# A change to a kernel

A Trainium2 kernel in raw Bass. Each change is traced through the code before it is run; then its result is given, and at the end why.

## The inputs

From the reference program:

~~~python
D_MODEL = 2048
BATCH = 1
SEQ = 256
DEPTH = 2
HEAD_DIM = 128
N_MIX_HEADS = D_MODEL // HEAD_DIM
A_HEADS = N_MIX_HEADS // 4
B_HEADS = (N_MIX_HEADS - A_HEADS) // 2
C_HEADS = N_MIX_HEADS - A_HEADS - B_HEADS
C_KV_HEADS = 2
A_KEY_DIM = 128
A_CHUNK = 16
DILATED_PATTERNS = ((128, 1), (512, 4), (2048, 16))
C_WINDOW = 128
BLOCK = 128
ROPE_THETA = 500000.0
ROPE_DIM = HEAD_DIM // 4
D_FF = 5632
CONV_WIDTH = 3
LN_EPS = 1e-5
ALPHA = (2 * DEPTH) ** 0.25
BETA = (8 * DEPTH) ** -0.25
A_KEY_WIDTH = A_HEADS * A_KEY_DIM
A_WIDTH = A_HEADS * HEAD_DIM
B_WIDTH = B_HEADS * HEAD_DIM
C_WIDTH = C_HEADS * HEAD_DIM
C_KV_WIDTH = C_KV_HEADS * HEAD_DIM
MIX_WIDTH = A_WIDTH + B_WIDTH + C_WIDTH
PROJ_SIZES = (A_KEY_WIDTH, A_KEY_WIDTH, A_WIDTH, A_WIDTH,
              B_WIDTH, B_WIDTH, B_WIDTH,
              C_WIDTH, C_KV_WIDTH, C_KV_WIDTH)
VALUE_BLOCKS = (2, 6, 9)
IN_WIDTH = sum(PROJ_SIZES)
kernel_name = "hybrid_hgrn2_dilated_swa_sink_convffn"
def setup_inputs(seed: int = 0) -> dict:
    key = jax.random.key(seed)
    ks = jax.random.split(key, 24)
    f32 = jnp.float32
    x = jax.random.normal(ks[0], (BATCH, SEQ, D_MODEL), f32)
    blocks = []
    for j, size in enumerate(PROJ_SIZES):
        w = jax.random.normal(ks[1 + j], (DEPTH, D_MODEL, size), f32) * D_MODEL ** -0.5
        if j in VALUE_BLOCKS:
            w = w * BETA
        blocks.append(w)
    w_in = jnp.concatenate(blocks, axis=-1)
    lb_logits = jax.random.normal(ks[11], (DEPTH, A_KEY_WIDTH), f32)
    a_norm_w = 1.0 + 0.02 * jax.random.normal(ks[12], (DEPTH, HEAD_DIM), f32)
    c_sinks = jax.random.normal(ks[13], (DEPTH, C_HEADS), f32)
    w_out = jax.random.normal(ks[14], (DEPTH, MIX_WIDTH, D_MODEL), f32) * (MIX_WIDTH ** -0.5) * BETA
    ln1_g = 1.0 + 0.02 * jax.random.normal(ks[15], (DEPTH, D_MODEL), f32)
    ln1_b = 0.02 * jax.random.normal(ks[16], (DEPTH, D_MODEL), f32)
    w_gate = jax.random.normal(ks[17], (DEPTH, D_MODEL, D_FF), f32) * D_MODEL ** -0.5
    w_up = jax.random.normal(ks[18], (DEPTH, D_MODEL, D_FF), f32) * (D_MODEL ** -0.5) * BETA
    conv_w = jax.random.normal(ks[19], (DEPTH, CONV_WIDTH, D_FF), f32) * CONV_WIDTH ** -0.5
    conv_b = 0.02 * jax.random.normal(ks[20], (DEPTH, D_FF), f32)
    w_down = jax.random.normal(ks[21], (DEPTH, D_FF, D_MODEL), f32) * (D_FF ** -0.5) * BETA
    ln2_g = 1.0 + 0.02 * jax.random.normal(ks[22], (DEPTH, D_MODEL), f32)
    ln2_b = 0.02 * jax.random.normal(ks[23], (DEPTH, D_MODEL), f32)
    return {"x": x, "w_in": w_in, "lb_logits": lb_logits, "a_norm_w": a_norm_w, "c_sinks": c_sinks,
            "w_out": w_out, "ln1_g": ln1_g, "ln1_b": ln1_b, "w_gate": w_gate, "w_up": w_up,
            "conv_w": conv_w, "conv_b": conv_b, "w_down": w_down, "ln2_g": ln2_g, "ln2_b": ln2_b}
def setup_inputs(seed=0):
    import zlib
    import numpy as np
    out = dict(_drawn_inputs(seed))
    spreads = {}
    factors = {'lb_logits': 5.882, 'a_norm_w': 23.48, 'c_sinks': 31.86, 'conv_b': 8.0}
    for name, (base, spread) in spreads.items():
        noise = np.random.default_rng([zlib.crc32(name.encode()), seed]).standard_normal(out[name].shape)
        drawn = base * np.exp(spread * noise) if base else spread * noise
        out[name] = __import__('jax').numpy.asarray(drawn.astype(out[name].dtype))
    for name, factor in factors.items():
        out[name] = (out[name] * factor).astype(out[name].dtype)
    return out
~~~

## The kernel

This version passes the check below. Parts that the changes do not touch are left out, as marked.

~~~python
import itertools
import math
from contextlib import ExitStack
import concourse.bass as bass
import numpy as np
from concourse import mybir
D_MODEL, SEQ, DEPTH, HEAD, D_FF, TAPS = 2048, 256, 2, 128, 5632, 3
A_HEADS, B_HEADS, C_HEADS, C_KV = 4, 6, 6, 2
PATTERNS, C_WINDOW = ((128, 1), (512, 4), (2048, 16)), 128
IN_WIDTH = (4 * A_HEADS + 3 * B_HEADS + C_HEADS + 2 * C_KV) * HEAD
ROPE_THETA, ROPE = 500000.0, HEAD // 4
EPS = 1e-5
ALPHA = (2 * DEPTH) ** 0.25
SCALE = HEAD ** -0.5
NEG = -1e30
P = 128
TT = SEQ // P
KT = D_MODEL // P
FT = D_FF // P
CW = 512
GK = 2
GC = KT // GK
GD = FT // GK
RING = 6
NC_IN, NC_OUT, NC_FF = IN_WIDTH // CW, D_MODEL // CW, D_FF // CW
BASE_OUT = NC_IN * GC
OUT_SETS_AT = (96, 99, 102)
OUT_SETS = len(OUT_SETS_AT)
OUT_STEP = (94, *OUT_SETS_AT[1:])
OUT_FORM_STEP = (62, 68, 74)
OUT_LENGTHS = (GC, GC - OUT_SETS, GC - OUT_SETS, GC)
OUT_STARTS = [BASE_OUT + sum(OUT_LENGTHS[:c]) for c in range(NC_OUT)]
OUT_ENDS = [OUT_STARTS[c] + OUT_LENGTHS[c] for c in range(NC_OUT)]
BASE_FFN = OUT_ENDS[-1]
BASE_DOWN = BASE_FFN + 2 * NC_FF * GC
SETS_AT = ((8, 12, 16, 20, 24, 28), (40, 43, 46, 49, 52, 54))
SETS = [(half, i) for half in range(2) for i in range(len(SETS_AT[half]))]
SET_AFTER = [SETS_AT[half][i] for half, i in SETS]
SET_LOAD = [-1] + SET_AFTER[:-1]
HALF_GROUPS = [2 * (GD - len(a)) for a in SETS_AT]
DOWN = sum(HALF_GROUPS)
DOWN_ENDS = [HALF_GROUPS[0] // 2, HALF_GROUPS[0], HALF_GROUPS[0] + HALF_GROUPS[1] // 2, DOWN]
PREPARED = len(SETS_AT[0])
FORM_STEP = [a - 1 for a in SET_AFTER]
SUM_STEP = SET_AFTER
LOW_STEP = [a + 1 - half for (half, i), a in zip(SETS, SET_AFTER)]
PRODUCTS = ("A12", "S4", "A11", "S3", "S1", "S2", "A22")
FACTORS = ("B21", "B22", "B11", "T3", "T1", "T2", "T4")
PER_SET = len(FACTORS)
SLOT = {"T1": 0, "B11": 1, "B12": 2, "T3": 2, "B21": 3, "B22": 4, "T2": 5, "T4": 6}
RUNS = ((3, 5), (0, 3), (5, 7))
RUN_OF = [next(r for r, (lo, hi) in enumerate(RUNS) if lo <= SLOT[name] < hi) for name in FACTORS]
LAST_READ = (4, 2)
TARGET = (0, 2, 4, 7, 5, 6, 1)
GROUPS = BASE_DOWN + DOWN
def down_group(n):
    c = next(c for c in range(NC_OUT) if n < DOWN_ENDS[c])
    first = (0, *DOWN_ENDS)[c]
    return c, n - first, n - first + len(SETS_AT[c // 2])
def ring_slot(layer, n):
    return (layer * GROUPS + n) % RING
def ring_fill(layer, n):
    return (layer * GROUPS + n) // RING + 1
LAG = 3
SKEW = 5
X_PIECES = (14, 16, 18, 20)
WARM = 2
AHEAD = 2
NORM_STEPS = 4
HALVED = 2
HW = CW // 2
AFF = 4
PRE = RING - SKEW
F_CHUNK, Q_CHUNK, I_CHUNK, G_CHUNK = 1, 0, 2, 3
ORDER = [F_CHUNK, Q_CHUNK] + list(range(4, NC_IN - 2)) + [NC_IN - 1, NC_IN - 2, I_CHUNK, G_CHUNK]
QB0 = 4 * A_HEADS
VB0 = QB0 + 2 * B_HEADS
QC0 = VB0 + B_HEADS
VC0 = QC0 + C_HEADS + C_KV
def qk_slot(block):
    if QB0 <= block < VB0:
        return block - QB0
    if QC0 <= block < VC0:
        return 2 * B_HEADS + block - QC0
    return None
def chunk_blocks(chunk):
    return range(4 * chunk, 4 * chunk + 4)
def parts(chunk):
    runs = []
    for name, b0, b1 in (("staged", 0, VB0), ("vB", VB0, QC0), ("staged", QC0, VC0), ("vC", VC0, 4 * NC_IN)):
        lo, hi = max(b0, 4 * chunk), min(b1, 4 * chunk + 4)
        if lo < hi:
            runs.append((name, lo, hi))
    return runs
def rope_blocks(chunk):
    return [b - 4 * chunk for b in chunk_blocks(chunk) if qk_slot(b) is not None]
def turned_pairs(chunk):
    if chunk in (F_CHUNK, Q_CHUNK):
        return [0, 1]
    return sorted({b // 2 for b in rope_blocks(chunk)})
LEVELS = 8
LEVEL_COLS = P + (LEVELS - 1) * P // 2
N_HEADS = B_HEADS + C_HEADS
MIX_ORDER = [2, 3, 4, 5, 6, 7, 0, 1]
def out_group(p):
    c = next(c for c in range(NC_OUT) if p < OUT_ENDS[c])
    j = p - OUT_STARTS[c]
    return c, j, MIX_ORDER[j + GC - OUT_LENGTHS[c]]
WHEN = {}
TURN_LATE = 4
for i, chunk in enumerate(ORDER):
    WHEN["evac", i] = GC * i + 7
    if turned_pairs(chunk):
        WHEN["turn", i] = GC * (i + 1) + 3 + (i == TURN_LATE)
for n in range(LEVELS + 1):
    WHEN["level", n] = 21 + 3 * n
for k, at in enumerate([46, 49, 52, 56, 59, 62, 68, 71, 76, 78, 80, 82]):
    WHEN["score", k], WHEN["finish", k], WHEN["flip", k], WHEN["value", k] = at, at + 1, at + 3, at + 5
WHEN["mirror", 0] = 81
WHEN["hout", 0], WHEN["hsquare", 0], WHEN["hscale", 0] = 84, 85, 86
WHEN["hgate", 0], WHEN["hturn", 0] = 88, 90
for n in range(GC):
    WHEN["mixsplit", n] = BASE_OUT - 4 + n + (n >= GC - 2)
WHEN["yevac", 0] = OUT_ENDS[0] - 1
KINDS = ["evac", "turn", "level", "mirror", "hout", "hsquare", "hscale", "flip", "value", "finish", "score",
         "hgate", "hturn", "mixsplit", "yevac"]
STEPS = {}
for (kind, k), at in sorted(WHEN.items(), key=lambda w: (w[1], KINDS.index(w[0][0]), w[0][1])):
    STEPS.setdefault(at, []).append((kind, k))
POOL_STEPS = {}
for (kind, k), at in sorted(WHEN.items(), key=lambda w: w[1] - 3.1 * (w[0][0] == "level")):
    if kind in ("level", "evac"):
        POOL_STEPS.setdefault(at - 3 * (kind == "level"), []).append((kind, k))
TURNS = [i for i in range(len(ORDER)) if ("turn", i) in WHEN]
ROPES = [i for i in TURNS if rope_blocks(ORDER[i])]
B_TURN = max(i for i in TURNS if chunk_blocks(ORDER[i])[0] < VB0 and rope_blocks(ORDER[i]))
C_TURN = ORDER.index(NC_IN - 1)
C_TURN_LAST = ORDER.index(NC_IN - 2)
C_EARLY = 4 * (NC_IN - 2) - QC0
I_AT, G_AT = ORDER.index(I_CHUNK), ORDER.index(G_CHUNK)
V_FIRST = {max(chunk_blocks(chunk)[0], VB0) - VB0: i for i, chunk in enumerate(ORDER)
           if any(VB0 <= b < QC0 for b in chunk_blocks(chunk))}
def in_banks(i):
    return (0, 1) if i % 2 == 0 else (2, 3)
def out_banks(c):
    return in_banks(c + 1)
def spare_bank(which):
    return (out_banks, in_banks)[which](NC_OUT - 2)[1]
def bank_uses():
    uses = [[("xturn", 0)] for _ in range(8)]
    for p in range(BASE_FFN):
        if p < BASE_OUT and p % GC == 0:
            for b in in_banks(p // GC):
                uses[b].append(("proj", p // GC))
        if p in OUT_STARTS:
            for b in out_banks(OUT_STARTS.index(p)):
                uses[b].append(("out", OUT_STARTS.index(p)))
        if p == OUT_SETS_AT[0]:
            for b in (4, 5, 6, 7):
                uses[b].append(("oprod", 0))
        for kind, k in STEPS.get(p, ()):
            banks = {"turn": None, "level": (6, 7) if k == 0 else (6 + k % 2,), "score": (6 + k % 2,),
                     "flip": (4,), "value": (5,), "hout": (6, 7), "mirror": (7,), "hturn": (4, 5)}.get(kind, ())
            if kind == "turn":
                banks = [4 + pair for pair in turned_pairs(ORDER[k])]
            for b in banks:
                uses[b].append((kind, k))
    uses[spare_bank(0)].append(("half", 0))
    for b in range(8):
        uses[b].append(("xturn", 1))
    for c in range(NC_OUT):
        for b in in_banks(c):
            uses[b].append(("down", c))
    for half in range(2):
        for b in (4, 5, 6, 7):
            uses[b].append(("prod", half))
    uses[spare_bank(1)].append(("half", 1))
    return uses
USES = bank_uses()
FULL = [[u for u in bank if u[0] not in ("proj", "out", "down", "half", "prod", "oprod")] for bank in USES]
PAR_LN = (2 * KT, 0)
PAR_CONV = 4 * KT
PAR_COLS = 4 * KT + (TAPS + 1) * FT
ACT_LINKS, FFN_LINKS = 8, 8 * NC_FF
LB_AT = GC + 1
PIECES = TT * NC_OUT
AFFINE_AT = GC + 1
TAIL_CHUNK = NC_FF - (2 * D_MODEL * 4) // (4 * 2 * SEQ * 4)
PAIRS = 2 * NC_FF
POOL_PIECE = NC_OUT - 1
GB_AT, GB_STEP = 61, 2
GAIN_BANKS, BIAS_BANKS = (4, 5, 6), (7, 0, 1)
ROWS_AT = 128
MASKS = 16 * 3
def program(nc, x, x_t, w_in, lb_t, a_norm_w, c_sinks, w_out, ln1_g, ln1_b, w_gate, w_up, par_t,
            w_down, ln2_g, ln2_b, c_ident, c_flip, c_bias, c_level, c_rope, out):
    F32, F32R, U8 = mybir.dt.float32, mybir.dt.float32r, mybir.dt.uint8
    ACT, ALU, AX = mybir.ActivationFunctionType, mybir.AluOpType, mybir.AxisListType
    ctx = ExitStack()
    with ctx:
        def sb(name, shape, dt=F32):
            return ctx.enter_context(nc.sbuf_tensor(name, shape, dt))
        def sem(name):
            return ctx.enter_context(nc.semaphore(name))
        raw_at = (nc.sbuf_base + 31) // 32 * 32
        raw = sb("raw", [P, RING, GK, CW])
        wlo = nc.alloc_sbuf_tensor_at("wlo", [P, RING, GK, CW], F32R, offset=raw_at)
        whi = sb("whi", [P, RING, GK, CW], F32R)
        xT_at = (nc.sbuf_base + 31) // 32 * 32
        xT = sb("xT", [P, KT, 2, SEQ], F32R)
        sraw = nc.alloc_sbuf_tensor_at("sraw", [P, 7, CW], F32, offset=xT_at)
        slo = nc.alloc_sbuf_tensor_at("slo", [P, 7, CW], F32R, offset=xT_at)
        shi = nc.alloc_sbuf_tensor_at("shi", [P, 7, CW], F32R, offset=xT_at + 7 * CW * 4)
        hsum = nc.alloc_sbuf_tensor_at("hsum", [P, GK, SEQ], F32, offset=xT_at + 14 * CW * 4)
        hform = nc.alloc_sbuf_tensor_at("hform", [P, 4, P], F32, offset=xT_at + 15 * CW * 4)
        xres = sb("xres", [P, TT, D_MODEL])
        mix_at = (nc.sbuf_base + 31) // 32 * 32
        mix = sb("mix", [P, KT, SEQ])
        forms = nc.alloc_sbuf_tensor_at("forms", [P, KT, 2, P], F32R, offset=mix_at)
        flat = mix[:, :, :].rearrange("p k s -> p (k s)")
        lnb2 = flat.rearrange("p (a d) -> p a d", a=2)
        fsum = flat[:, 0:1024].rearrange("p (q m s) -> p q m s", q=2, m=2)
        fconv = flat[:, 1024:2048].rearrange("p (q m s) -> p q m s", q=2, m=2)
        fsilu = flat[:, 2048:3072].rearrange("p (q m s) -> p q m s", q=2, m=2)
        ident = sb("ident", [P, P])
        parT = sb("parT", [P, PAR_COLS])
        conv = parT[:, PAR_CONV:].rearrange("p (a f) -> p a f", f=FT)
        parC = sb("parC", [P, TAPS + 1, 4])
        rope = sb("rope", [P, 2, TT, ROPE])
        sinks = sb("sinks", [P, N_HEADS])
        lbw = sb("lbw", [P, 6, DEPTH, A_HEADS])
        lbc = sb("lbc", [P, 2, 1, A_HEADS])
        stats = sb("stats", [P, TT, NC_OUT + 1, 6])
        mv = sb("mv", [P, TT, 2])
        lns = sb("lns", [P, 3, TT])
        hd = sb("hd", [P, 2, 5, TT])
        hs = sb("hs", [P, 4, TT * A_HEADS])
        anorm = sb("anorm", [P, HEAD])
        spare = sb("spare", [P, 10 + LEVELS])
        eps = sb("eps", [P, 1])
        here = (nc.sbuf_base + 31) // 32 * 32
        arena_base = here + (ROWS_AT - here) % 1024
        ctx.enter_context(nc.sbuf_tensor("arena", [P, (arena_base - here) // 4 + FT * 2 * SEQ], F32))
        hT = nc.alloc_sbuf_tensor_at("hT", [P, FT, 2, SEQ], F32R, offset=arena_base)
        forms_end = nc.alloc_sbuf_tensor_at("forms_end", [P, 3, 2, P], F32R, offset=arena_base + FT * 2 * SEQ * 4)
        lnb1 = nc.alloc_sbuf_tensor_at("lnb1", [P, 2, D_MODEL], F32,
                                       offset=arena_base + FT * 2 * SEQ * 4 - 2 * D_MODEL * 4)
        place = [arena_base]
        def at(name, shape, dt=F32, size=4):
            t = nc.alloc_sbuf_tensor_at(name, shape, dt, offset=place[0])
            place[0] += int(np.prod(shape[1:])) * size
            assert place[0] <= arena_base + FT * 2 * SEQ * 4, place[0] - arena_base
            return t
        oforms = [nc.alloc_sbuf_tensor_at(f"oforms{k}", [P, 4, 2, P], F32R, offset=arena_base + (0, 4096, 16384)[k])
                  for k in range(OUT_SETS)]
        qT = at("qT", [P, A_HEADS, SEQ])
        kT = at("kT", [P, A_HEADS, SEQ])
        pre = at("pre", [P, A_HEADS, SEQ])
        suf = at("suf", [P, A_HEADS, SEQ])
        assert place[0] == arena_base + 16384
        ql = at("ql", [P, A_HEADS, SEQ])
        kl = at("kl", [P, A_HEADS, P])
        att = at("att", [P, A_HEADS * TT, P])
        att01 = at("att01", [P, A_HEADS, P])
        iA = at("iA", [P, TT, CW])
        gA = at("gA", [P, TT, CW])
        out_at = place[0]
        qkT = at("qkT", [P, 2 * B_HEADS + C_HEADS + C_KV, SEQ])
        vB = at("vB", [P, TT, B_HEADS * HEAD])
        vC = at("vC", [P, TT, C_KV * HEAD])
        assert place[0] - out_at == 14 * CW * 4
        oraw = nc.alloc_sbuf_tensor_at("oraw", [P, 7, CW], F32, offset=out_at)
        olo = nc.alloc_sbuf_tensor_at("olo", [P, 7, CW], F32R, offset=out_at)
        ohi = nc.alloc_sbuf_tensor_at("ohi", [P, 7, CW], F32R, offset=out_at + 7 * CW * 4)
        staged = at("staged", [P, 2, TT, CW])
        prob = at("prob", [P, 2, 3 * P])
        probT = at("probT", [P, 2, 3 * P])
        bias = at("bias", [P, 2, 3 * P])
        level = at("level", [P, TT, LEVEL_COLS], U8, 1)
        flip = at("flip", [P, P])
        iM = at("iM", [P, CW])
        ropetmp = at("ropetmp", [P, TT, 4 * ROPE])
        aff = qkT[:, 0:2 * AFF, :].rearrange("p (i k) s -> p i k s", i=AFF)
        osb = pre[:, :, :].rearrange("p h s -> p (h s)").rearrange("p (t c) -> p t c", t=TT)
        osq = suf[:, :, :].rearrange("p h s -> p (h s)").rearrange("p (t c) -> p t c", t=TT)
        heads = lambda m: m.rearrange("p t (h c) -> p (t h) c", c=HEAD)
        keys = (slice(0, P), slice(P, 3 * P))
        ps = ctx.enter_context(nc.psum_tensor("ps", [P, 8, CW], F32))
        raw_in = [sem(f"raw_in{s}") for s in range(RING)]
        hi_done, lo_done, pe_used = sem("hi_done"), sem("lo_done"), sem("pe_used")
        psum_full = [sem(f"psum_full{b}") for b in range(8)]
        psum_free = [sem(f"psum_free{b}") for b in range(8)]
        x_in, xres_in = [sem(f"x_in{b}") for b in range(GC)], sem("xres_in")
        const_in, rope_in, lb_in = sem("const_in"), sem("rope_in"), sem("lb_in")
        masks_in, params_in, small_in = sem("masks_in"), sem("params_in"), sem("small_in")
        ln1_in, ln2_in = sem("ln1_in"), sem("ln2_in")
        spare_set, warm_set = sem("spare_set"), sem("warm_set")
        half_in, half_hi, half_lo = sem("half_in"), sem("half_hi"), sem("half_lo")
        half_x_in, first_xhi, first_x = sem("half_x_in"), sem("first_xhi"), sem("first_x")
        lb_max, lb_exp = sem("lb_max"), sem("lb_exp")
        xhi_done, x_ready, natural = sem("xhi_done"), sem("x_ready"), sem("natural")
        scaled = sem("scaled")
        aff_half, half_xhi, half_x = sem("aff_half"), sem("half_xhi"), sem("half_x")
        rope_done, f_ready, qk_ready = sem("rope_done"), sem("f_ready"), sem("qk_ready")
        max_done, exp_done, prob_done = sem("max_done"), sem("exp_done"), sem("prob_done")
        ovar_done, ostd_done, gate_done, o_gated = (sem("ovar_done"), sem("ostd_done"), sem("gate_done"),
                                                    sem("o_gated"))
        ln_var, ln_std, ln_done = sem("ln_var"), sem("ln_std"), sem("ln_done")
        half_done, conv_done, silu_done = sem("half_done"), sem("conv_done"), sem("silu_done")
        h_full, h_hi, h_done = sem("h_full"), sem("h_hi"), sem("h_done")
        act_link, dve_link, pool_link, ffn_link = (sem("act_link"), sem("dve_link"), sem("pool_link"),
                                                   sem("ffn_link"))
        taps_done, centred = sem("taps_done"), [sem(f"centred{t}") for t in range(TT)]
        half_tile = sem("half_tile")
        first_tile, ln_scale, ln_act = sem("first_tile"), sem("ln_scale"), sem("ln_act")
        pool_fin, z_done, gb_ready = sem("pool_fin"), sem("z_done"), sem("gb_ready")
        set_in = [sem(f"set_in{kk}") for kk in range(GK)]
        set_sums, set_hi, set_lo, set_used = sem("set_sums"), sem("set_hi"), sem("set_lo"), sem("set_used")
        hsum_done, hform_done, hform_hi, hform_lo = (sem("hsum_done"), sem("hform_done"), sem("hform_hi"),
                                                     sem("hform_lo"))
        oset_in = [sem(f"oset_in{kk}") for kk in range(GK)]
        oset_sums, oset_hi, oset_lo, oset_used = (sem("oset_sums"), sem("oset_hi"), sem("oset_lo"),
                                                  sem("oset_used"))
        oform_done, oform_hi, oform_lo = sem("oform_done"), sem("oform_hi"), sem("oform_lo")
        fin_done, out_done, first_rows = sem("fin_done"), sem("out_done"), sem("first_rows")
        CREDIT = RING
        def wait_full(eng, layer, bank, use):
            eng.wait_ge(psum_full[bank], layer * len(FULL[bank]) + (FULL[bank].index(use) + 1))
        def wait_free(pe, layer, bank, use):
            pe.wait_ge(psum_free[bank], layer * len(USES[bank]) + (USES[bank].index(use) + 1))
        def wait_read(eng, layer, bank, use):
            eng.wait_ge(psum_free[bank], layer * len(USES[bank]) + (USES[bank].index(use) + 2))
        def wait_groups(eng, layer, n):
            eng.wait_ge(pe_used, layer * GROUPS + (n + CREDIT))
        def naturals(layer, which):
            return PIECES * (2 * layer + which)
        def carry_wait(eng, n):
            if eng is nc.vector:
                eng.memset(spare[:, n:n + 1], 0.0)
            else:
                eng.tensor_tensor(spare[:, n:n + 1], spare[:, 0:1], spare[:, 0:1], ALU.add)
        class Link:
            def __init__(self, eng, semaphore):
                self.eng, self.sem, self.base, self.n = eng, semaphore, 0, 0
            def __call__(self, ins):
                self.n += 1
                ins.then_inc(self.sem, 1)
                self.eng.wait_ge(self.sem, self.base + self.n)
        def set_count(layer, k):
            return layer * len(SETS) + k + 1
        def pair_count(layer, pair):
            return layer * PREPARED + pair + 1
        def third_form(pair):
            if pair < len(SETS_AT[1]):
                return hT[:, GK * pair, :, P:SEQ]
            return forms[:, KT - 1, :, :]
        def three_forms(pair):
            if 3 * pair + 3 <= KT:
                return forms[:, 3 * pair:3 * pair + 3, :, :]
            return forms_end[:, :, :, :]
        def operand(pair, name):
            if name == "S3":
                return third_form(pair)
            if name in ("S1", "S2", "S4"):
                return three_forms(pair)[:, ("S1", "S2", "S4").index(name), :, :]
            t, kk = int(name[1]) - 1, int(name[2]) - 1
            return hT[:, GK * pair + kk, :, t * P:(t + 1) * P]
        def oset_count(layer, k):
            return layer * OUT_SETS + k + 1
        def out_operand(k, name):
            if name[0] == "S":
                return oforms[k][:, ("S1", "S2", "S4", "S3").index(name), :, :]
            t, kk = int(name[1]) - 1, int(name[2]) - 1
            return xT[:, GK * MIX_ORDER[k] + kk, :, t * P:(t + 1) * P]
        def x_quarter(c):
            return x[:, :, c * CW:(c + 1) * CW].rearrange("b (t p) d -> p (b t) d", p=P)
        block = ctx.enter_context(nc.Block())
        @block.sync
        def _(sp):
            def load(w, layer, moving, n, row, col):
                s = ring_slot(layer, moving + n)
                wait_groups(sp, layer, moving + n + 1 - RING)
                if row == 0:
                    sp.sem_inc(first_rows, 1)
                src = w[bass.ds(layer, 1), row * P:(row + GK) * P, bass.ds(col, CW)]
                sp.dma_start(raw[:, s, :, :], src.rearrange("l (k p) n -> p (l k) n", p=P)).then_inc(raw_in[s], 16)
            for layer in range(DEPTH):
# ... lines 388 to 420 left out
                for c in range(0, NC_FF):
                    for half, w in enumerate((w_gate, w_up)):
                        for j in range(GC):
                            load(w, layer, c * (2 * GC), BASE_FFN + half * GC + j, j * GK, c * CW)
                for n in range(DOWN):
                    c, _, pair = down_group(n)
                    load(w_down, layer, 0, BASE_DOWN + n, pair * GK, c * CW)
# ... lines 428 to 459 left out
            def row(a, layer):
                return a[layer:layer + 1, :]
# ... lines 462 to 474 left out
            def constants(layer):
                carry_wait(pool, 1)
                pool.dma_start(bias[:, :, :], c_bias.rearrange("a p s -> p a s")).then_inc(masks_in, 16)
                pool.dma_start(level[:, :, :], c_level[:, :, :]).then_inc(masks_in, 16)
                pool.dma_start(flip[:, :], c_flip[:, :]).then_inc(masks_in, 16)
                pool.dma_start(anorm[:, :], row(a_norm_w, layer).broadcast_to([P, HEAD])).then_inc(small_in, 16)
                pool.dma_start(sinks[:, B_HEADS:N_HEADS], row(c_sinks, layer).broadcast_to([P, C_HEADS]))\
                    .then_inc(small_in, 16)
# ... lines 483 to 575 left out
        def _(act):
# ... lines 577 to 581 left out
            def split_hi(layer, moving, n):
                s = ring_slot(layer, moving + n)
                act.wait_ge(raw_in[s], 16 * ring_fill(layer, moving + n))
                wait_groups(act, layer, moving + (n + 1 - RING))
                act.activation(whi[:, s, :, :], raw[:, s, :, :], ACT.Copy).then_inc(hi_done, 1)
            def first_hi():
                act.wait_ge(half_in, 16)
                act.activation(whi[:, 0, 0, :], raw[:, 0, 0, :], ACT.Copy).then_inc(half_hi, 1)
                act.wait_ge(raw_in[0], 16)
                act.activation(whi[:, 0, 1, :], raw[:, 0, 1, :], ACT.Copy).then_inc(hi_done, 1)
                act.wait_ge(x_in[0], 16)
                act.activation(xT[:, 1, 0, :], mix[:, 1, :], ACT.Copy).then_inc(xhi_done, 1)
# ... lines 594 to 626 left out
            def gain_or_bias(layer, n):
                a, c = divmod(n, POOL_PIECE)
                bank = (GAIN_BANKS, BIAS_BANKS)[a][c]
                if n == 0:
                    act.wait_ge(ln2_in, 32 * DEPTH)
                    act.wait_ge(h_full, layer * PAIRS + PAIRS)
                wait_read(act, layer, bank, ("down", 2) if bank < 4 else ("prod", 1))
                act.activation(ps[:, bank, :], lnb2[:, a, c * CW:(c + 1) * CW], ACT.Copy).then_inc(gb_ready, 1)
            def low_sum(layer, c, half, q):
                wait_groups(act, layer, c * (2 * GC) + (BASE_FFN + (half + 1) * GC))
                b = 4 * half + 2 * q
                act.activation(fsum[:, q, :, :], ps[:, b:b + 2, SEQ:2 * SEQ], ACT.Copy).then_inc(half_done, 1)
            def silu(layer, c, q):
                act.wait_ge(conv_done, layer * PAIRS + c * 2 + (q + 1))
                act.activation(fsilu[:, q, :, :], fconv[:, q, :, :], ACT.Silu).then_inc(silu_done, 1)
            def hidden_hi(layer, c, q):
                act.wait_ge(h_full, layer * PAIRS + c * 2 + (q + 1))
                act.activation(hT[:, bass.ds(c * 4 + 2 * q, 2), 0, :], fconv[:, q, :, :], ACT.Copy)\
                    .then_inc(h_hi, 1)
# ... lines 646 to 670 left out
            def form_high(layer, pair):
                act.wait_ge(hform_done, 3 * pair_count(layer, pair))
                act.activation(three_forms(pair)[:, :, 0, :], hform[:, 0:3, :], ACT.Copy)
                act.activation(third_form(pair)[:, 0, :], hform[:, 3, :], ACT.Copy).then_inc(hform_hi, 1)
# ... lines 675 to 700 left out
            for layer in range(DEPTH):
# ... lines 702 to 795 left out
                for c in range(TAIL_CHUNK, NC_FF):
                    ffn_chunk(layer, c, False)
                for n in range(DOWN):
                    split_hi(layer, 0, BASE_DOWN + n)
                    set_steps(layer, n)
                    if n in (3, 5):
                        low_sum(layer, NC_FF - 1, 1, (n - 3) // 2)
                    if n in (4, 6):
                        hidden_hi(layer, NC_FF - 1, (n - 4) // 2)
                    if layer == DEPTH - 1 and 0 <= n - GB_AT < 2 * POOL_PIECE // GB_STEP:
                        for k in range(GB_STEP):
                            gain_or_bias(layer, GB_STEP * (n - GB_AT) + k)
                if layer + 1 < DEPTH:
                    for n in range(PRE):
# ... lines 810 to 815 left out
        def _(dve):
# ... lines 817 to 824 left out
            def bounds_max():
                dve.wait_ge(lb_in, 16)
                link(dve.reduce_max(t0[:, 0, :], logits.rearrange("p l h -> p h l"), AX.X))
                dve.tensor_tensor(logits, logits, t0[:, 0:1, :].broadcast_to([P, DEPTH, A_HEADS]), ALU.subtract)\
                    .then_inc(lb_max, 1)
# ... lines 830 to 839 left out
            def split_lo(layer, moving, n):
                s = ring_slot(layer, moving + n)
                dve.wait_ge(hi_done, layer * GROUPS + moving + (n + 1))
                dve.tensor_tensor(wlo[:, s, :, :], raw[:, s, :, :], whi[:, s, :, :].bitcast(F32), ALU.subtract)\
                    .then_inc(lo_done, 1)
# ... lines 845 to 859 left out
            def x_split(layer, which, b):
                if b == 0:
                    first_tiles(layer, which)
                    return
                wait_read(dve, layer, b, ("xturn", which))
                dve.tensor_copy(xT[:, 2 * b:2 * b + 2, 0, :], aff[:, b % AFF, :, :]).then_inc(xhi_done, 1)
                low_part(layer, 16 * which + b, 2 * b, aff[:, b % AFF, :, :])
# ... lines 867 to 877 left out
            def low_part(layer, n, kt, whole):
                dve.wait_ge(xhi_done, layer * 24 + (n + 1))
                dve.tensor_tensor(xT[:, kt:kt + 2, 1, :], whole, xT[:, kt:kt + 2, 0, :].bitcast(F32),
                                  ALU.subtract).then_inc(x_ready, 1)
            def y_chunk(layer, which, c, banks):
                use = ("out", "down")[which]
                wait_groups(dve, layer, OUT_ENDS[c] if which == 0 else BASE_DOWN + DOWN_ENDS[c])
                before, behind = (which, c) in ((0, 2), (1, 1), (1, 3)), (which, c) in ((0, 1), (1, 0), (1, 2))
                if c == 0 and layer + which == 0:
                    dve.wait_ge(xres_in, 16 * NC_OUT)
                if c == 0 and layer + which > 0:
                    dve.wait_ge(natural, naturals(layer, which))
                cols = slice(c * CW, (c + 1) * CW)
                if which == 0 and behind:
                    dve.wait_ge(oset_used, PER_SET * oset_count(layer, OUT_SETS - 1))
                if which == 1 and behind:
                    dve.wait_ge(set_used, PER_SET * set_count(layer, (PREPARED, len(SETS))[c // 2] - 1))
                for t in range(TT):
                    if before:
                        dve.tensor_tensor(xres[:, t, cols], xres[:, t, cols], ps[:, banks[t], :], ALU.add)\
                            .then_inc(psum_free[banks[t]], 1)
                        continue
                    dve.scalar_tensor_tensor(xres[:, t, cols], xres[:, t, cols], ALPHA, ps[:, banks[t], :],
                                             ALU.mult, ALU.add).then_inc(psum_free[banks[t]], 1)
                if behind:
                    return
                for t in range(TT):
                    wait_read(dve, layer, banks[t], (use, c))
                    last = dve.bn_stats(stats[:, t, c, :], xres[:, t, cols])
                link(last)
            def add_products(layer, which, first, part):
                a, both = slice(first * CW, (first + 1) * CW), slice(first * CW, (first + 2) * CW)
                b = slice((first + 1) * CW, (first + 2) * CW)
                tokens = lambda bank: ps[:, bank, :].unsqueeze(1).broadcast_to([P, TT, CW])
                second = xres[:, 1, both].rearrange("p (c s) -> p c s", c=2)
                if part == 0:
                    for t in range(TT):
                        wait_read(dve, layer, t, (("out", "down")[which], first))
                    dve.scalar_tensor_tensor(xres[:, :, b], xres[:, :, b], ALPHA, tokens(4), ALU.mult, ALU.add)
                    link(dve.tensor_tensor(xres[:, :, a], xres[:, :, a], tokens(4), ALU.add))
                if part == 1:
                    link(dve.tensor_tensor(second, second, tokens(6), ALU.add))
                    link(dve.tensor_tensor(second, second, tokens(7), ALU.add))
                if part == 2:
                    link(dve.tensor_tensor(xres[:, 0, b], xres[:, 0, b], ps[:, 6, :], ALU.add))
                    link(dve.tensor_tensor(xres[:, :, b], xres[:, :, b], tokens(5), ALU.add))
            def free_products():
                for b in (4, 5, 6, 7):
                    dve.nop().then_inc(psum_free[b], 1)
            def chunk_stats(c):
                cols = slice(c * CW, (c + 1) * CW)
                for t in range(TT):
                    last = dve.bn_stats(stats[:, t, c, :], xres[:, t, cols])
                link(last)
            def out_form_sums(layer, k):
                count, b = oset_count(layer, k), MIX_ORDER[k]
                if count > 1:
                    dve.wait_ge(oform_lo, count - 1)
                wait_read(dve, layer, 5, ("value", 2 * b + 1 - A_HEADS))
                a11, a21, a12, a22 = (mix[:, 2 * b + kk, t * P:(t + 1) * P] for kk in range(GK) for t in range(TT))
                dve.tensor_tensor(kl[:, 0, :], a21, a22, ALU.add).then_inc(oform_done, 1)
                dve.tensor_tensor(kl[:, 3, :], a11, a21, ALU.subtract)
                dve.wait_ge(oform_done, 3 * count - 2)
                dve.tensor_tensor(kl[:, 1, :], kl[:, 0, :], a11, ALU.subtract).then_inc(oform_done, 1)
                dve.wait_ge(oform_done, 3 * count - 1)
                dve.tensor_tensor(kl[:, 2, :], a12, kl[:, 1, :], ALU.subtract).then_inc(oform_done, 1)
            def out_form_low(layer, k):
                dve.wait_ge(oform_hi, oset_count(layer, k))
                dve.tensor_tensor(oforms[k][:, :, 1, :], kl[:, :, :], oforms[k][:, :, 0, :].bitcast(F32),
                                  ALU.subtract).then_inc(oform_lo, 1)
            def out_set(layer, k):
                count = oset_count(layer, k)
                for kk in range(GK):
                    dve.wait_ge(oset_in[kk], 16 * count)
                if count > 1:
                    dve.wait_ge(oset_used, PER_SET * (count - 1))
                slot = lambda name: oraw[:, SLOT[name], :]
                dve.tensor_tensor(oraw[:, 0:3:2, :], oraw[:, 2:5:2, :], oraw[:, 1:3, :], ALU.subtract)\
                    .then_inc(oset_sums, 1)
                dve.wait_ge(oset_sums, 3 * count - 2)
                dve.tensor_tensor(slot("T2"), slot("B22"), slot("T1"), ALU.subtract).then_inc(oset_sums, 1)
                dve.wait_ge(oset_sums, 3 * count - 1)
                dve.tensor_tensor(slot("T4"), slot("B21"), slot("T2"), ALU.subtract).then_inc(oset_sums, 1)
                dve.wait_ge(oset_sums, 3 * count)
                for run in range(len(RUNS)):
                    slots = slice(*RUNS[run])
                    dve.wait_ge(oset_hi, len(RUNS) * (count - 1) + run + 1)
                    dve.tensor_tensor(olo[:, slots, :], oraw[:, slots, :], ohi[:, slots, :].bitcast(F32),
                                      ALU.subtract).then_inc(oset_lo, 1)
            def out_steps(layer, p):
                summed = OUT_SETS_AT[-1] + 3
                if p == summed:
                    y_chunk(layer, 0, 1, out_banks(1))
                if p == summed + 1:
                    add_products(layer, 0, 1, 0)
                if p == summed + 2:
                    add_products(layer, 0, 1, 1)
                    chunk_stats(1)
                if p == summed + 3:
                    add_products(layer, 0, 1, 2)
                    free_products()
                if p == summed + 4:
                    y_chunk(layer, 0, 2, out_banks(2))
                for k in range(OUT_SETS):
                    if p == OUT_FORM_STEP[k]:
                        out_form_sums(layer, k)
                    if p == OUT_FORM_STEP[k] + 2:
                        out_form_low(layer, k)
                    if p == OUT_STEP[k]:
                        out_set(layer, k)
            def form_sums(layer, pair):
                count = pair_count(layer, pair)
                k0 = GK * pair
                if count > 1:
                    dve.wait_ge(hform_lo, count - 1)
                dve.tensor_tensor(hsum[:, :, :], hT[:, k0:k0 + GK, 0, :].bitcast(F32),
                                  hT[:, k0:k0 + GK, 1, :].bitcast(F32), ALU.add).then_inc(hsum_done, 1)
                dve.wait_ge(hsum_done, count)
                a11, a21, a12, a22 = hsum[:, 0, 0:P], hsum[:, 0, P:SEQ], hsum[:, 1, 0:P], hsum[:, 1, P:SEQ]
                dve.tensor_tensor(hform[:, 0, :], a21, a22, ALU.add).then_inc(hform_done, 1)
                dve.tensor_tensor(hform[:, 3, :], a11, a21, ALU.subtract)
                dve.wait_ge(hform_done, 3 * count - 2)
                dve.tensor_tensor(hform[:, 1, :], hform[:, 0, :], a11, ALU.subtract).then_inc(hform_done, 1)
                dve.wait_ge(hform_done, 3 * count - 1)
                dve.tensor_tensor(hform[:, 2, :], a12, hform[:, 1, :], ALU.subtract).then_inc(hform_done, 1)
            def form_low(layer, pair):
                dve.wait_ge(hform_hi, pair_count(layer, pair))
                dve.tensor_tensor(three_forms(pair)[:, :, 1, :], hform[:, 0:3, :],
                                  three_forms(pair)[:, :, 0, :].bitcast(F32), ALU.subtract)
                dve.tensor_tensor(third_form(pair)[:, 1, :], hform[:, 3, :], third_form(pair)[:, 0, :].bitcast(F32),
                                  ALU.subtract).then_inc(hform_lo, 1)
            def set_sum(layer, k, part):
                count = set_count(layer, k)
                slot = lambda name: sraw[:, SLOT[name], :]
                if part == 0:
                    for kk in range(GK):
                        dve.wait_ge(set_in[kk], 16 * count)
                    if count > 1:
                        dve.wait_ge(set_used, PER_SET * (count - 1))
                    dve.tensor_tensor(sraw[:, 0:3:2, :], sraw[:, 2:5:2, :], sraw[:, 1:3, :], ALU.subtract)\
                        .then_inc(set_sums, 1)
                else:
                    dve.wait_ge(set_sums, 3 * count - 2)
                    dve.tensor_tensor(slot("T2"), slot("B22"), slot("T1"), ALU.subtract).then_inc(set_sums, 1)
                    dve.wait_ge(set_sums, 3 * count - 1)
                    dve.tensor_tensor(slot("T4"), slot("B21"), slot("T2"), ALU.subtract).then_inc(set_sums, 1)
            def set_low(layer, k):
                count = set_count(layer, k)
                dve.wait_ge(set_sums, 3 * count)
                for run in range(len(RUNS)):
                    slots = slice(*RUNS[run])
                    dve.wait_ge(set_hi, len(RUNS) * (count - 1) + run + 1)
                    dve.tensor_tensor(slo[:, slots, :], sraw[:, slots, :], shi[:, slots, :].bitcast(F32),
                                      ALU.subtract).then_inc(set_lo, 1)
            def set_steps(layer, n):
                for half in range(2):
                    summed = SETS_AT[half][-1] + 3
                    if n == summed:
                        y_chunk(layer, 1, 2 * half, in_banks(2 * half))
                    if n == summed + 1:
                        add_products(layer, 1, 2 * half, 0)
                    if n == summed + 2:
                        add_products(layer, 1, 2 * half, 1)
                        chunk_stats(2 * half)
                    if n == summed + 3:
                        add_products(layer, 1, 2 * half, 2)
                        free_products()
                if n == DOWN_ENDS[1] + LAG:
                    y_chunk(layer, 1, 1, in_banks(1))
                for k in range(len(SETS)):
                    if n == SUM_STEP[k]:
                        set_sum(layer, k, 0)
                    if k < PREPARED and n == FORM_STEP[k]:
                        form_sums(layer, k)
                    if k < PREPARED and n == FORM_STEP[k] + 1:
                        form_low(layer, k)
                    if n == LOW_STEP[k]:
                        set_sum(layer, k, 1)
                        set_low(layer, k)
            def last_chunk_and_norm(layer, which):
                c, banks = NC_OUT - 1, (out_banks, in_banks)[which](NC_OUT - 1)
                last_norm = layer * 2 + which == 2 * DEPTH - 1
                cols, late = slice(c * CW, (c + 1) * CW), banks[0] if last_norm else spare_bank(which)
                early_cols, late_cols = slice(c * CW, c * CW + HW), slice(c * CW + HW, (c + 1) * CW)
                for t in range(TT):
                    records = NC_OUT
                    if t == 0:
                        dve.wait_ge(first_tile, layer * 2 + (which + 1))
                    else:
                        dve.wait_ge(half_tile, layer * 2 + (which + 1))
                    if which == 0:
                        dve.scalar_tensor_tensor(xres[:, t, cols], xres[:, t, cols], ALPHA, ps[:, banks[t], :],
                                                 ALU.mult, ALU.add).then_inc(psum_free[banks[t]], 1)
                    else:
                        dve.tensor_tensor(xres[:, t, cols], xres[:, t, cols], ps[:, banks[t], :], ALU.add)\
                            .then_inc(psum_free[banks[t]], 1)
                    wait_read(dve, layer, banks[t], (("out", "down")[which], c))
                    if t == 0:
                        link(dve.bn_stats(stats[:, t, c, :], xres[:, t, cols]))
                    else:
                        dve.bn_stats(stats[:, t, c, :], xres[:, t, early_cols])
                        wait_groups(dve, layer, (BASE_FFN, GROUPS)[which])
                        whole = dve.tensor_tensor(xres[:, t, late_cols], xres[:, t, late_cols],
                                                  ps[:, late, HW:CW], ALU.add)
                        if last_norm:
                            link(whole)
                        else:
                            whole.then_inc(psum_free[late], 1)
                            wait_read(dve, layer, late, ("half", which))
                        link(dve.bn_stats(stats[:, t, c + 1, :], xres[:, t, late_cols]))
                        records = NC_OUT + 1
                    carry_wait(dve, 4 + which)
                    dve.bn_aggr(mv[:, t, :], stats[:, t, 0:records, :].rearrange("p c s -> p (c s)")).then_inc(ln_var, 1)
                    if last_norm:
                        if t == 0:
                            dve.wait_ge(gb_ready, 2 * POOL_PIECE)
                        dve.wait_ge(ln_var, layer * 4 + (2 * which + t + 1))
                        centre(t, 0)
                    dve.wait_ge(ln_std, layer * 4 + (2 * which + t + 1))
                    link(dve.reciprocal(lns[:, 2, t:t + 1], lns[:, 1, t:t + 1]))
                    if last_norm:
                        dve.scalar_tensor_tensor(lns[:, 0, t:t + 1], mv[:, t, 0:1], -1.0, lns[:, 2, t:t + 1],
                                                 ALU.mult, ALU.mult).then_inc(ln_scale, 1)
                        for piece in range(1, POOL_PIECE):
                            centre(t, piece)
                            finish(t, piece - 1)
                        finish(t, POOL_PIECE - 1)
                        continue
                    if t == 0:
                        dve.scalar_tensor_tensor(lns[:, 0, t:t + 1], mv[:, t, 0:1], -1.0, lns[:, 2, t:t + 1],
                                                 ALU.mult, ALU.mult).then_inc(ln_scale, 1)
                    for c0, c1 in (((0, 2 * CW),), ((0, CW // 2), (CW // 2, 2 * CW), (2 * CW, D_MODEL)))[t]:
                        dve.tensor_scalar(xres[:, t, c0:c1], xres[:, t, c0:c1], mv[:, t, 0:1],
                                          lns[:, 2, t:t + 1], ALU.subtract, ALU.mult).then_inc(ln_done, 1)
            def centre(t, c):
                cols = slice(c * CW, (c + 1) * CW)
                dve.scalar_tensor_tensor(xres[:, t, cols], xres[:, t, cols], mv[:, t, 0:1], ps[:, GAIN_BANKS[c], :],
                                         ALU.subtract, ALU.mult).then_inc(centred[t], 1)
            def finish(t, c):
                cols = slice(c * CW, (c + 1) * CW)
                dve.wait_ge(centred[t], c + 1)
                dve.scalar_tensor_tensor(xres[:, t, cols], xres[:, t, cols], lns[:, 2, t:t + 1], ps[:, BIAS_BANKS[c], :],
                                         ALU.mult, ALU.add).then_inc(fin_done, 1)
            def own(layer, c, n):
                dve.wait_ge(ffn_link, layer * FFN_LINKS + c * 8 + n)
            def gate(layer, c, q):
                dve.wait_ge(half_done, layer * (2 * PAIRS) + c * 4 + (q + 1))
                b = 2 * q
                g, y = fsum[:, q, :, :], fconv[:, q, :, :]
                dve.tensor_tensor(g, ps[:, b:b + 2, 0:SEQ], g, ALU.add).then_inc(ffn_link, 1)
                own(layer, c, 3 * q + 1)
                tap = lambda j, m: parC[:, j, 2 * q + m:2 * q + m + 1]
                for m in range(2):
                    ins = dve.tensor_scalar(y[:, m, :], g[:, m, :], tap(TAPS - 1, m), tap(TAPS, m),
                                            ALU.mult, ALU.add)
                ins.then_inc(ffn_link, 1)
                own(layer, c, 3 * q + 2)
                for m in range(2):
                    ins = dve.scalar_tensor_tensor(y[:, m, 1:], g[:, m, 0:SEQ - 1], tap(1, m), y[:, m, 1:],
                                                   ALU.mult, ALU.add)
                ins.then_inc(ffn_link, 1)
                own(layer, c, 3 * q + 3)
                for m in range(2):
                    ins = dve.scalar_tensor_tensor(y[:, m, 2:], g[:, m, 0:SEQ - 2], tap(0, m), y[:, m, 2:],
                                                   ALU.mult, ALU.add)
                ins.then_inc(conv_done, 1)
            def up(layer, c, q):
                dve.wait_ge(half_done, layer * (2 * PAIRS) + c * 4 + (q + 3))
                b = 4 + 2 * q
                u = fsum[:, q, :, :]
                dve.tensor_tensor(u, ps[:, b:b + 2, 0:SEQ], u, ALU.add).then_inc(ffn_link, 1)
                own(layer, c, 7 + q)
                dve.wait_ge(silu_done, layer * PAIRS + c * 2 + (q + 1))
                dve.tensor_tensor(fconv[:, q, :, :], u, fsilu[:, q, :, :], ALU.mult).then_inc(h_full, 1)
            def hidden_lo(layer, c, q):
                dve.wait_ge(h_hi, layer * PAIRS + c * 2 + (q + 1))
                tiles = bass.ds(c * 4 + 2 * q, 2)
                dve.tensor_tensor(hT[:, tiles, 1, :], fconv[:, q, :, :], hT[:, tiles, 0, :].bitcast(F32),
                                  ALU.subtract).then_inc(h_done, 1)
            def ffn_chunk(layer, c, first):
                for j in range(GC):
                    if first:
                        x_split(layer, 1, j)
                    if not first or j >= PRE:
                        split_lo(layer, c * (2 * GC), BASE_FFN + j)
                    if not first:
                        if j in (3, 5):
                            up(layer, c - 1, (j - 3) // 2)
                        if j in (5, 7):
                            hidden_lo(layer, c - 1, (j - 5) // 2)
                if not first:
                    dve.wait_ge(conv_done, layer * PAIRS + c * 2)
                dve.tensor_copy(parC[:, :, :], conv[:, :, bass.ds(c * 4, 4)]).then_inc(taps_done, 1)
                for j in range(GC):
                    split_lo(layer, c * (2 * GC), BASE_FFN + GC + j)
                    if j == 3:
                        dve.wait_ge(taps_done, layer * NC_FF + c + 1)
                        if not first:
                            dve.wait_ge(h_done, layer * PAIRS + c * 2)
                    if j in (3, 5):
                        gate(layer, c, (j - 3) // 2)
            for layer in range(DEPTH):
# ... lines 1180 to 1293 left out
                for c in range(1, NC_FF):
                    ffn_chunk(layer, c, False)
                for n in range(DOWN):
                    split_lo(layer, 0, BASE_DOWN + n)
                    if n in (3, 5):
# ... lines 1299 to 1307 left out
        def _(pe):
# ... lines 1309 to 1338 left out
            def rows_times_chunk(layer, n, stationary, kts, banks, first, last, second_tile=None, held=None):
                pe.wait_ge(lo_done, layer * GROUPS + (n + 1 + CREDIT))
                for t in range(TT):
                    if t == 1 and second_tile is not None:
                        wait_free(pe, layer, banks[1], ("proj", 0))
                    ins = rows_times_group(layer, n, stationary, kts, banks[t], t, first and banks[t] != held, last,
                                           second_tile if t == 0 else None)
                ins.then_inc(pe_used, 1)
# ... lines 1347 to 1432 left out
            def long_product(s, kk, kt, m, bank):
                return pe.matmul(ps[:, bank, :], whi[:, s, kk, m * P:(m + 1) * P],
                                 xT[:, kt, :, :].rearrange("p a s -> p (a s)"), start=kt == 0, stop=kt == KT - 1)
            def short_product(s, kk, kt, m, bank):
                return pe.matmul(ps[:, bank, 0:SEQ], wlo[:, s, kk, m * P:(m + 1) * P], xT[:, kt, 0, :],
                                 start=False, stop=False, skip_group_check=True)
# ... lines 1439 to 1497 left out
            for layer in range(DEPTH):
# ... lines 1499 to 1653 left out
                for c in range(1, NC_FF):
                    ffn_chunk(layer, c, False)
                for n in range(DOWN - SKEW):
                    c, j, pair = down_group(n)
                    if n == 0:
# ... lines 1659 to 1671 left out
def attention_bias():
    lag = np.arange(SEQ)[:, None] - np.arange(SEQ)[None, :]
    count = sum(((lag >= 0) & (lag % d == 0) & (lag // d <= w // d)).astype(np.float64) for w, d in PATTERNS)
    window = (lag >= 0) & (lag < C_WINDOW)
    log_count = np.where(count > 0, np.log(np.maximum(count, 1)), NEG)
    both = np.stack([log_count, np.where(window, 0.0, NEG)]).astype(np.float32)
    return np.concatenate([both[:, 0:P, 0:P], both[:, P:SEQ, :]], axis=2)
def level_masks():
    j, i = np.arange(P)[:, None], np.arange(P)[None, :]
    masks = [j == i]
    for n in range(1, LEVELS):
        h = 2 ** (n - 1)
        second = [q for q in range(P) if q // h % 2 == 1]
        masks.append(((j // (2 * h) == i // (2 * h)) & (j // h % 2 == 0))[:, second])
    masks = np.concatenate(masks, axis=1).astype(np.uint8)
    return np.stack([masks, masks[::-1]], axis=1)
def rope_tables():
    inv = np.float32(ROPE_THETA) ** (-np.arange(0, ROPE, 2, dtype=np.float32) / np.float32(ROPE))
    angle = (np.arange(SEQ, dtype=np.float32)[:, None] * inv.astype(np.float32)[None, :]).astype(np.float64)
    cos, sin = np.cos(angle), np.sin(angle)
    return np.stack([np.concatenate([cos, cos], 1), np.concatenate([-sin, sin], 1)]).astype(np.float32)
_INS = ["x", "x_t", "w_in", "lb_t", "a_norm_w", "c_sinks", "w_out", "ln1_g", "ln1_b", "w_gate", "w_up", "par_t",
        "w_down", "ln2_g", "ln2_b"]
def laid_out(inputs):
    columns = lambda a: a.reshape(DEPTH, -1, P).transpose(0, 2, 1)
    rows = [inputs[n] for n in ("ln1_g", "ln1_b", "ln2_g", "ln2_b")] + [inputs["conv_w"][:, j] for j in range(TAPS)]
    return {"x_t": inputs["x"][0].T,
            "lb_t": inputs["lb_logits"].reshape(DEPTH, A_HEADS, P).transpose(2, 0, 1),
            "par_t": np.concatenate([columns(a) for a in rows + [inputs["conv_b"]]], axis=2)}
def kernel(**inputs):
# ... lines 1702 to 1712 left out
    for name, a in values:
        arrays[f"in_{name}_dram"] = a
        args.append(nc.dram_tensor(f"in_{name}_dram", a.shape, _mybir.dt.from_np(a.dtype), kind="ExternalInput").ap())
    args.append(nc.dram_tensor("out_0_dram", (1, SEQ, D_MODEL), _mybir.dt.float32, kind="ExternalOutput").ap())
# ... lines 1717 to 1720 left out
~~~

## The check

Each version is built for the chip and then run in the instruction-level simulator with its race detector on. The run must end, and the outputs must be finite and agree with the reference within bounds. A version can fail by a data race, a semaphore race, a deadlock, NaN or inf, wrong values, a read of memory that it has not written, or a refusal by the build. The simulator fills memory that was never written with NaN and refuses most reads of bytes that still belong to an earlier tile.

## Change 1, to the kernel above

~~~diff
--- before.py
+++ after.py
@@ -188,7 +188,7 @@
 TAIL_CHUNK = NC_FF - (2 * D_MODEL * 4) // (4 * 2 * SEQ * 4)
 PAIRS = 2 * NC_FF
 POOL_PIECE = NC_OUT - 1
-GB_AT, GB_STEP = 61, 2
+GB_AT, GB_STEP = 62, 2
 GAIN_BANKS, BIAS_BANKS = (4, 5, 6), (7, 0, 1)
 ROWS_AT = 128
 MASKS = 16 * 3
@@ -1036,10 +1036,11 @@
                         y_chunk(layer, 1, 2 * half, in_banks(2 * half))
                     if n == summed + 1:
                         add_products(layer, 1, 2 * half, 0)
-                    if n == summed + 2:
+                    if n == summed + 2 + half:
                         add_products(layer, 1, 2 * half, 1)
+                    if n == (summed + 2, DOWN - 1)[half]:
                         chunk_stats(2 * half)
-                    if n == summed + 3:
+                    if n == summed + 3 + half:
                         add_products(layer, 1, 2 * half, 2)
                         free_products()
                 if n == DOWN_ENDS[1] + LAG:
~~~

### Trace

1. The diff, in order.
 - `GB_AT` goes 61 to 62 with `GB_STEP` 2. This is the step in the ScalarE down loop where `gain_or_bias` runs; it touches PSUM banks 4, 5, 6, 7, 0, 1 and semaphore `gb_ready`.
 - `add_products(..., 1)` moves to `summed + 2 + half`; it touches `xres`, banks 6 and 7, and `dve_link`.
 - `chunk_stats(2 * half)` gets its own test, `(summed + 2, DOWN - 1)[half]`; it touches `xres` and `stats`.
 - `add_products(..., 2)` and `free_products()` move to `summed + 3 + half`; they touch banks 5 and 6, `xres`, and `psum_free[4..7]`.

2. Constants. D_FF 5632 gives FT = 44 and GD = 22. Each half of `SETS_AT` has 6 entries, so `HALF_GROUPS` = [32, 32], DOWN = 64, and `DOWN_ENDS` = [16, 32, 48, 64]. `summed` is 28 + 3 = 31 for half 0 and 54 + 3 = 57 for half 1. `POOL_PIECE` = NC_OUT - 1 = 3.

3. Vector steps, half 0. `y_chunk` is at 31, part 0 at 32, part 1 and stats at 33, part 2 and the frees at 34. This is unchanged.

4. Vector steps, half 1. `y_chunk(…, 2, …)` is at 57, part 0 at 58, part 1 at 60 (was 59), part 2 and frees at 61 (was 60), stats at 63 (was 59). All are below 64, so each runs once per layer. Could the stats of chunk 2 now read values that are not final? With first = 2, part 2 writes only `b`, chunk 3. Chunk 2 gets its last write in part 1, `second` over `both`, which ends in `link(...)`, and the link makes VectorE wait on completion. At 63 chunk 2 is final. `stats[:, t, 2, :]` is read by `bn_aggr` after the loop, and `chunk_stats` closes with `link(last)`. One VectorE queue is FIFO, so that link's wait, for the t = 1 record, sits behind the t = 0 one and before `bn_aggr`. The order holds.

5. Does chunk 3 get all its terms before `last_chunk_and_norm`? Part 0 scales it by ALPHA, part 1 adds banks 6 and 7 to token tile 1, part 2 adds 6 and 5 at step 61. Each overlapping pair has a link between: part 0's final link covers only its last instruction explicitly, but the engine-attached increment waits behind the FIFO predecessor. The relative order of parts is the old one, so no new adjacency of writes appears except stats, taken in step 4.

6. Does the later free block ScalarE for ever? For banks 4 to 7, `wait_read(act, layer, bank, ("prod", 1))` needs the `dve.nop().then_inc(psum_free[b], 1)` of VectorE step 61. VectorE at 61 needs `hi_done` up to group 61, and ScalarE has issued `split_hi` for 61 and 62 before the gains of step 62. No cycle there. Banks 0 and 1 wait for ("down", 2), freed by `y_chunk` at 57. The nops carry increments only after linked reads of banks 5 and 6, so an overwrite of those banks stays behind the reads.

7. ScalarE gains, by hand. The test is `0 <= n - GB_AT < 2 * POOL_PIECE // GB_STEP`, that is `0 <= n - 62 < 3`, so n = 62, 63, 64. The loop is `for n in range(DOWN)`, whose last n is 63.
 - n = 62: calls 0 and 1, a = 0, banks 4 and 5.
 - n = 63: calls 2 and 3, bank 6 (a = 0, c = 2) and bank 7 (a = 1, c = 0).
 - n = 64 does not exist: calls 4 and 5, banks 0 and 1, are never issued.
 Before, n = 61, 62, 63 gave all six.

8. Who waits on the count? In `last_chunk_and_norm`, with `last_norm` and t == 0: `dve.wait_ge(gb_ready, 2 * POOL_PIECE)`, a wait for 6. The printed increment is one per `gain_or_bias` call, hence 4. Could left-out lines supply the other two? Part of the ScalarE tail is not printed. The old loop issued exactly calls 0 to 5, matching the threshold of 6, and the diff adds no other call. The old count is fully accounted for by the printed loop, so nothing printed makes up two.

9. Consequence. On layer 1, second norm, VectorE stops after `bn_aggr` of tile 0 with `gb_ready` at 4. `centre`, `finish` and `fin_done` never follow, so the final output never completes. This happens on every schedule. The missing fills also mean BIAS_BANKS[1] and [2] would hold down-projection values, but VectorE stops at the wait before `finish` reads them.

10. Weighing. The product and statistics moves are sound: the riskiest, stats at 63, is closed by part 1's link and part 2's writing only chunk 3. The certain fault is the gain schedule running off the end of a 64-step loop, leaving a wait for 6 with 4 increments. The forecast is a hang, with wrong bias reads only behind it.

Verdict before the run: it deadlocks (chance of passing: 3 in 100).

### Result

The version deadlocked.

~~~text
DeadlockException: Deadlock detected!
simulate(): machine quiescent with 12 timeline(s) still parked — deadlock:
  Core 0: DVE is stuck at I-9418 (EventSemaphore, just before kernel.py:1115): gb_ready (Sem191) is 4 and must be >= 6. Everything found on this core that adds to it has run; ACT I-5428 (Activation, kernel.py:634) is the last in program order.
  Core 0: PL is stuck at I-2197 (TensorTensor, kernel.py:573): z_done (Sem190) is 0 and must be >= 1. ACT I-5433 (Activation, kernel.py:625) would add 1, but ACT is stuck at it; 1 more instruction would add to it.
  Core 0: SP is stuck at I-1710 (DMACopy, kernel.py:447): fin_done (Sem211) is 0 and must be >= 1. DVE I-9426 (TensorScalarPtr, kernel.py:1120) would add 1, but comes 5 instructions after I-9418, where DVE is stuck; 5 more instructions would add to it.
  Core 0: ACT is 
~~~

## Trying a fix

Steps 7 to 9 found this fault: at kernel.py:1115 `gb_ready` is 4 and must be >= 6, because `GB_AT` = 62 leaves two of three steps. All six `gain_or_bias` calls must fit in steps 62 and 63; `GB_STEP` = 3 supplies that and keeps the later start.

~~~diff
--- before.py
+++ after.py
@@ -189,5 +189,5 @@
 PAIRS = 2 * NC_FF
 POOL_PIECE = NC_OUT - 1
-GB_AT, GB_STEP = 62, 2
+GB_AT, GB_STEP = 62, 3
 GAIN_BANKS, BIAS_BANKS = (4, 5, 6), (7, 0, 1)
 ROWS_AT = 128
~~~

The test becomes `0 <= n - 62 < 2`; steps 62 and 63 issue calls 0 to 2 and 3 to 5, so `gb_ready` reaches 6. The order of banks is unchanged. Banks 4 to 7 are freed at VectorE step 61, which needs only `split_hi` up to 61, already issued; banks 0 and 1 are freed at 57. The remaining risk is a left-out use of `GB_STEP` or a second fault in the final norm, hidden by the hang. Both look unlikely. Chance of passing: 93 in 100.

The patched version passed the check.

The pass confirms that all six fills are issued in steps 62 and 63, and that the later products, frees and statistics hold beside them in the simulator; no chip ran the patched version. The patch cures the fault and adds no ordering. It gives up the spread over three steps: two steps now hold three calls each. The frees of banks 4 to 7 need more than `split_hi` up to 61: `y_chunk` at step 57, ahead of them in VectorE's queue, also waits on `pe_used` and `set_used`. The remark on a left-out use of `GB_STEP` was a guess at unprinted lines. No printed place repeats the slip.

## Why change 1 failed

A wait for at least a count needs increments that add up to its threshold. That is arithmetic in the code: the wait asks for `2 * POOL_PIECE`, while the loop bound DOWN limits how many calls run. Before the change the guard's last step was 63, the loop's last step too, so nothing was cut off, but there was no slack. A chip would hang too, since the missing instructions are not in the program; the Trainium skill's page on debugging hangs lists unsatisfiable semaphore waits as a cause.

The trace in hindsight. The forecast of the trace was right. Step 7 decided it by running the guard against the 64-step loop, and step 8 compared the calls issued with the threshold. Step 8 rested in part on left-out ScalarE lines and said so; the message settles that doubt, since everything found that adds to `gb_ready` has run. Steps 4 to 6 concern the moved products, statistics and frees. The patched version keeps all of these moves together with a complete gain schedule and passes, which supports their verdict that the moves are sound, though no run tested each move alone.

To carry over. When a change delays the start of work spread over loop steps, recompute the last step it needs against the loop's end, then compare the increments actually issued with the fixed threshold that waits for them.
